# A change to a kernel

A Trainium2 kernel in Tile. Each change is traced through the code before it is run; then its result is given, and at the end why.

## The inputs

From the reference program:

~~~python
D_MODEL = 1024
BATCH = 1
SEQ = 1024
DEPTH = 2
N_MIXERS = 4
DN_ALPHA = (2.0 * DEPTH) ** 0.25
DN_BETA = (8.0 * DEPTH) ** -0.25
LN_EPS = 1e-5
GDN_HEADS = 8
GDN_DK = D_MODEL // GDN_HEADS
GDN_DV = D_MODEL // GDN_HEADS
GDN_CONV = 4
GDN_CHUNK = 64
RET_HEADS = 4
RET_DK = D_MODEL // RET_HEADS
RET_DV = 2 * D_MODEL // RET_HEADS
RET_CHUNK = 128
RET_ROPE_BASE = 10000.0
GMLP_CHUNK = 128
GMLP_WIDTH = 2 * D_MODEL
GMLP_GROUPS = 8
SB_HEADS = 16
SB_DH = D_MODEL // SB_HEADS
SB_BLOCK = 128
FFN_HIDDEN = ((8 * D_MODEL // 3 + 255) // 256) * 256
FFN_CONV = 3
kernel_name = 'hybrid_interleaved_gdn_ret_gmlp_sb_trunk'
F32 = jnp.float32
_drawn_inputs = setup_inputs
def setup_inputs(seed: int = 0) -> dict:
    key = jax.random.key(seed)
    ks = jax.random.split(key, 32)
    D, F = D_MODEL, FFN_HIDDEN
    def nrm(i, shape, scale):
        return jax.random.normal(ks[i], shape, F32) * scale
    gdn_qkv = 2 * GDN_HEADS * GDN_DK + GDN_HEADS * GDN_DV
    gdn_in = gdn_qkv + GDN_HEADS * GDN_DV + 2 * GDN_HEADS
    ret_in = 2 * RET_HEADS * RET_DK + 2 * RET_HEADS * RET_DV
    a_vals = jax.random.uniform(ks[14], (GDN_HEADS,), F32, 1.0, 16.0)
    dt = jnp.exp(jax.random.uniform(ks[15], (GDN_HEADS,), F32, math.log(1e-3), math.log(1e-1)))
    return {
        'x': nrm(0, (BATCH, SEQ, D), 1.0),
        'c': nrm(1, (BATCH, D), 1.0),
        'cond_w': nrm(2, (D, D), D ** -0.5),
        'cond_b': nrm(3, (D,), 0.01),
        'ada_w': nrm(4, (DEPTH, D, 6 * D), 0.1 * D ** -0.5),
        'ada_b': nrm(5, (DEPTH, 6 * D), 0.01),
        'ln_g': 1.0 + nrm(6, (DEPTH, 2, D), 0.02),
        'ln_b': nrm(7, (DEPTH, 2, D), 0.02),
        'ffn_up': nrm(8, (DEPTH, D, 2 * F), D ** -0.5),
        'ffn_conv_w': nrm(9, (DEPTH, FFN_CONV, F), FFN_CONV ** -0.5),
        'ffn_conv_b': nrm(10, (DEPTH, F), 0.01),
        'ffn_down': nrm(11, (DEPTH, F, D), DN_BETA * F ** -0.5),
        'gdn_w_in': nrm(12, (D, gdn_in), D ** -0.5),
        'gdn_conv_w': nrm(13, (GDN_CONV, gdn_qkv), GDN_CONV ** -0.5),
        'gdn_a_log': jnp.log(a_vals),
        'gdn_dt_bias': dt + jnp.log(-jnp.expm1(-dt)),
        'gdn_norm_w': 1.0 + nrm(16, (GDN_DV,), 0.02),
        'gdn_w_out': nrm(17, (GDN_HEADS * GDN_DV, D), DN_BETA * (GDN_HEADS * GDN_DV) ** -0.5),
        'ret_w_in': nrm(18, (D, ret_in), D ** -0.5),
        'ret_w_out': nrm(19, (RET_HEADS * RET_DV, D), DN_BETA * (RET_HEADS * RET_DV) ** -0.5),
        'gmlp_w_in': nrm(20, (D, 2 * GMLP_WIDTH), D ** -0.5),
        'gmlp_ln_g': 1.0 + nrm(21, (GMLP_WIDTH,), 0.02),
        'gmlp_ln_b': nrm(22, (GMLP_WIDTH,), 0.02),
        'gmlp_w_s': nrm(23, (GMLP_GROUPS, GMLP_CHUNK, GMLP_CHUNK), GMLP_CHUNK ** -0.5),
        'gmlp_b_s': 1.0 + nrm(24, (GMLP_GROUPS, GMLP_CHUNK), 0.01),
        'gmlp_w_out': nrm(25, (GMLP_WIDTH, D), DN_BETA * GMLP_WIDTH ** -0.5),
        'sb_w_in': nrm(26, (D, 3 * D), D ** -0.5),
        'sb_w_out': nrm(27, (D, D), DN_BETA * D ** -0.5),
    }
def setup_inputs(seed=0):
    import zlib
    import numpy as np
    out = dict(_drawn_inputs(seed))
    spreads = {}
    factors = {'cond_b': 32.393, 'ada_b': 4.77, 'ffn_conv_b': 8.0, 'gdn_norm_w': 22.961}
    for name, (base, spread) in spreads.items():
        noise = np.random.default_rng([zlib.crc32(name.encode()), seed]).standard_normal(out[name].shape)
        drawn = base * np.exp(spread * noise) if base else spread * noise
        out[name] = __import__('jax').numpy.asarray(drawn.astype(out[name].dtype))
    for name, factor in factors.items():
        out[name] = (out[name] * factor).astype(out[name].dtype)
    return out
~~~

## The kernel

This version passes the check below. Parts that the changes do not touch are left out, as marked.

~~~python
import math
from contextlib import ExitStack, nullcontext
import numpy as np
import concourse.bass as bass
from concourse import mybir
from concourse._compat import with_exitstack
F32 = mybir.dt.float32
F32R = mybir.dt.float32r
AF = mybir.ActivationFunctionType
ALU = mybir.AluOpType
AX = mybir.AxisListType
P = 128
D = 1024
S = 1024
KT = D // P
HALF = 512
NCH = S // P
GH = 8
RH = 4
# ... lines 20 to 23 left out
ALPHA = 4.0 ** 0.25
BAL = {"r11": 0, "r12": 0, "r22": 0, "rS1": 0, "rS2": 0, "rS3": 0, "rS4": 0, "rw21": 0, "rwT1": 0, "rwT2": 0, "rwT3": 0, "rwT4": 0, "rn": 0, "rh": 1, "011": 0, "012": 0, "022": 0, "0S1": 0, "0S2": 0, "0S3": 0, "0S4": 0, "0w21": 0, "0wT1": 0, "0wT2": 0, "0wT3": 0, "0wT4": 0, "0n": 1, "0h": 0, "f11": 0, "f12": 0, "f22": 0, "fS1": 0, "fS2": 0, "fS3": 0, "fS4": 0, "fw21": 0, "fwT1": 0, "fwT2": 0, "fwT3": 0, "fwT4": 0, "fn": 1, "fh": 0, "gw": 99, "gh": 0, "gn": 3, "b1": 0, "b2": 0, "b3": 0, "b4": 0, "bT": 0, "ba": 0, "rw11": 0, "rw22": 0, "0w11": 0, "0w22": 0, "fw11": 0, "fw22": 0}
LN_EPS = 1e-5
@with_exitstack
def trunk_kernel(ctx: ExitStack, tc, A):
    nc = tc.nc
    pe, act, dve, pool, sp = nc.tensor, nc.scalar, nc.vector, nc.gpsimd, nc.sync
    cp = ctx.enter_context(tc.tile_pool(name="cp", bufs=1))
    sb = ctx.enter_context(tc.tile_pool(name="sb", bufs=1))
# ... lines 33 to 39 stand in the diff
        if tag in ("qkv", "auh"):
            return tl(tag, [P, HALF], dt, name), tl(tag, [P, HALF], dt, name)
        t = tl(tag, [P, 2, HALF], dt, name)
        return t[:, 0], t[:, 1]
    def ct(name, shape, dt=F32):
        return cp.tile(shape, dt, tag=name, name=name)
    def acc_tile():
        return ps.tile([P, HALF], F32, tag="acc", name="acc", bufs=4)
    def mm_tile():
        return ps.tile([P, HALF], F32, tag="mm", name="mm", bufs=2)
    def sc_tile():
        return ps.tile([P, HALF], F32, tag="sc", name="sc", bufs=2)
    def acc4():
        return [acc_tile(), acc_tile(), acc_tile(), acc_tile()]
# ... lines 54 to 57 left out
    def v4(ap):
        return ap.rearrange("p (c f) -> p c f", f=P)
    def flat(ap):
        return ap.rearrange("p a b -> p (a b)")
    def hs(half):
        return slice(half * HALF, (half + 1) * HALF)
    xs = [dr.tile([S, D], F32, tag=f"xs{i}", name=f"xs{i}") for i in range(3)]
    oTd = [dr.tile([GH, P, S], F32, tag="oTd0", name="oTd0")]
    def split(dst_h, dst_l, src, eng=dve):
        act.activation(dst_h, src, AF.Copy)
# ... lines 68 to 73 left out
    def load_w(src, tags=("wh", "wl"), raw="wr", eng=dve):
        wr = tl(raw, [P, D])
        anchor["w"] = sp.dma_start(wr, src)
        wh = tl(tags[0], [P, D], F32R, name="wh")
        wl = tl(tags[1], [P, D], F32R, name="wl")
        split(wh, wl, wr, eng)
        return kn(wh), kn(wl)
    def mm3(acc, w, k, hl, first, last, mm=pe.matmul):
        wh, wl = w
        mm(acc, wl[:, k], hl[0], start=first, stop=False)
        mm(acc, wh[:, k], hl[1], start=False, stop=False)
        mm(acc, wh[:, k], hl[0], start=False, stop=last)
    bg, pend = [], []
    bg_ps = [None]
    bg_tag = ["wr"]
    def bg_step(tile=mm_tile):
# ... lines 90 to 92 left out
        while pend and (pend[0][0] <= 0 or not bg):
            pend.pop(0)[1]()
            if not bg:
                break
        if bg:
            nxt = bg.pop(0)()
            if nxt:
                pend.append(list(nxt))
    rowq, rowp = [], []
    def row_step():
        if rowp:
            rowp.pop()()
        if rowq:
            nxt = rowq.pop(0)()
            if nxt:
                rowp.append(nxt[1])
    def gemm_feat(src, hT_, step=True):
        w = load_w(src)
        accs = [acc_tile() for _ in hT_]
# ... lines 112 to 114 left out
        if step:
            bg_step(acc_tile)
        return accs
    cT = ct("cT", [P, KT])
    sp.dma_start(cT, A["cT"])
    dtb = ct("dtb", [P, GH])
    sp.dma_start(dtb, A["gdn_dt_bias"].to_broadcast([P, GH]))
    nea = ct("nea", [P, GH])
    sp.dma_start(nea, A["gdn_a_log"].to_broadcast([P, GH]))
    act.activation(nea, nea, AF.Exp)
# ... lines 125 to 127 left out
    mhalf = ct("mhalf", [P, NCH])
    pool.memset(mhalf, -0.5)
    phalf = ct("phalf", [P, NCH])
    pool.memset(phalf, 0.5)
    def col_sum(a, n, tile):
        pt = tile()
# ... lines 134 to 160 left out
    pt = col_sum(a0, NV, mm_tile)
# ... lines 162 to 177 left out
    def bg_ada(i, j, kind):
        box = {}
        def unit(nh, kp):
            wr = tl(bg_tag[0], [P, 2, HALF], name="mvw")
# ... lines 182 to 220 left out
    def fold(i, which, ln_idx):
# ... lines 222 to 224 left out
        scale = ct(f"fs{i}{which}", [P, KT])
# ... lines 226 to 230 left out
    def build_one(tag, xts, scale, shift, f, eng=dve):
        pt = mm_tile()
# ... lines 233 to 235 left out
        act.activation(tmp, pt, AF.Identity, bias=shift[:, f:f + 1], scale=scale[:, f:f + 1])
# ... lines 237 to 239 left out
    def build_hT(tag, xts, scale, shift, fr=range(KT)):
        return [build_one(tag, xts, scale, shift, f) for f in fr]
    def load_row(src, half, t, key=None, tag="lane"):
# ... lines 243 to 258 left out
    def proj_ln(half, nk, get_hl, wsrc, xsrc, G, key=None, final=None, hooks=(), per=2, tag="lane", done=None):
# ... lines 260 to 267 left out
        def mmt(acc, t, hl, w, kk, first, last):
            sl = slice(t * P, (t + 1) * P)
            wh, wl = w
# ... lines 271 to 274 left out
        for nh in range(2):
            accs = acc4()
            tail = []
# ... lines 278 to 355 left out
    def ln_hooks(half, xts, tag, vecs2, out, dst, key, npool=0):
# ... lines 357 to 360 left out
    def build_T(B, xts, scale, shift, tags):
        tags = dict(zip(("T1", "T2", "T3", "T4", "22"), tags))
        tags["12"] = tags["T1"]
        for nm in tags:
            B[nm] = [None] * 4
        def put(nm, k, src, eng=dve):
# ... lines 367 to 389 left out
        def rest():
            for k in range(4):
                t1, b22 = raw[k]
# ... lines 393 to 404 left out
    norm_w = vcol("norm_w")
# ... lines 406 to 414 left out
        act.activation(oh, acc, AF.Copy, scale=w[:, 3:4])
# ... lines 416 to 419 left out
    feats = {}
    ssq = {}
# ... lines 422 to 424 left out
        for half in range(2):
# ... lines 426 to 441 left out
    first = [None, GH, GH + 1, 0]
# ... lines 443 to 447 left out
    def load_first(n):
        ti = first[n]
# ... lines 450 to 494 left out
    xT = {}
    def turn(half, f):
        pt = mm_tile()
# ... lines 498 to 548 left out
        xT[0, f] = turn(0, f)
# ... lines 550 to 582 left out
    def first_out(n, half, acc):
        ti = first[n]
        if ti is None:
            t = tl("cv", [P, 516], name="ab")
            act.activation(t[0:AB, 0:HALF], acc[0:AB], AF.Copy)
            abh.append(t)
            return
        if half == 0:
            feats[ti] = two("qkv", F32, "qkv")
        prevs[ti] = conv_half(ti, acc, half, feats[ti], prevs.get(ti))
    for half in range(2):
# ... lines 594 to 596 left out
    act.activation(m_lowr, m_low, AF.Copy)
    def c64(name, dt=F32):
        return ct(name, [P, NCH, GH], dt)
    U, DT, R, St = {}, {}, {}, {}
# ... lines 601 to 604 left out
    events = {}
# ... lines 606 to 612 left out
    def pm(out, lhsT, rhs, start=True, stop=True, cost=0.216):
        pq(pe.matmul(out, lhsT, rhs, start=start, stop=stop), cost)
    def ptr(out, src):
        pq(pe.transpose(out, src, ident), 0.109)
    def after_ev(*names):
        return ("ev", names)
    def emit(name, lat=0.0):
        events[name] = clk[0] + lat
    def run(todo):
        pin[0] = None
        live_streams = [[pr, g, 0.0, None] for pr, g in todo]
        while live_streams:
            best = None
            nxt = None
            for s in live_streams:
                if s[3] is not None:
# ... lines 629 to 631 left out
                    elif all(n in events for n in s[3]):
                        s[2], s[3] = max(events[n] for n in s[3]), None
# ... lines 634 to 638 left out
                elif nxt is None or s[2] < nxt:
                    nxt = s[2]
            if best is None:
                assert nxt is not None, [(s[1].__name__, s[1].gi_frame.f_lineno, s[3], free) for s in live_streams]
# ... lines 643 to 647 left out
            elif isinstance(r, list):
                live_streams += [[pr, g, clk[0], None] for pr, g in r]
            elif isinstance(r, tuple):
                best[3] = r[1]
            elif callable(r):
                best[3] = r
            else:
                best[2] = clk[0] + r
    def fx(ti, n):
# ... lines 657 to 663 stand in the diff
        free[tag] -= n
    def give(tag, n):
        free[tag] += n
    g64, beta, sp1, negc = [c64(nm) for nm in ("g64", "beta", "sp1", "negc")]
    gh64, gl64 = c64("gh64", F32R), c64("gl64", F32R)
    eg = ct("eg", [P, 3, NCH, GH])
    egc, edl, egl = eg[:, 0], eg[:, 1], eg[:, 2]
    def gates():
        for q4 in range(2):
            pt = mm_tile()
            for c in range(4):
                pq(pe.transpose(pt[:, c * P:c * P + AB], abh[q4][0:AB, c * P:(c + 1) * P], ident[0:AB, 0:AB]), 0.109)
            pv = v4(pt)
            cs = slice(q4 * 4, (q4 + 1) * 4)
            ab = tl("sm2", [P, 4, 2 * GH], name="ab")
            dve.tensor_copy(ab, pv[:, :, 0:2 * GH])
            dve.tensor_tensor(ab, pv[:, :, 2 * GH:4 * GH], ab, ALU.add)
            dve.tensor_tensor(g64[:, cs], ab[:, :, 0:GH], bm(dtb, 4), ALU.add)
            dve.tensor_copy(beta[:, cs], ab[:, :, GH:2 * GH])
            yield 0.0
        act.activation(beta, beta, AF.Sigmoid)
        dve.tensor_scalar(sp1, g64, -1.0, None, ALU.mult)
        dve.tensor_tensor(sp1, sp1, g64, ALU.min)
        act.activation(sp1, sp1, AF.Exp)
        act.activation(sp1, sp1, AF.Ln, bias=1.0)
        dve.tensor_scalar(g64, g64, 0.0, None, ALU.max)
        dve.tensor_add(g64, g64, sp1)
        dve.tensor_tensor(g64, g64, bm(nea, NCH), ALU.mult)
        dve.tensor_copy(gh64, g64)
        dve.tensor_sub(gl64, g64, gh64)
        emit(("g",), LAT["g1"])
        yield LAT["g1"]
        pt = mm_tile()
        for j, m in enumerate((m_incl, m_low, ones)):
            pm(pt[:, j * 64:(j + 1) * 64], m, flat(g64), cost=0.12)
        act.activation(eg.rearrange("p a c h -> p (a c h)"), pt[:, 0:192], AF.Exp)
        dve.tensor_scalar(negc, egc, -1.0, None, ALU.mult)
    Ld = dr.tile([GH, P, S], F32, tag="Ld", name="Ld")
    mneg = ct("mneg", [P, P])
    dve.tensor_scalar(mneg, m_incl, 1e30, -1e30, ALU.mult, ALU.add)
    def decay(h):
        for q4 in range(2):
            yield from take("t2", 2)
            gm = [tl("t2", [P, 4, P], F32R, name="gm") for _ in range(2)]
# ... lines 708 to 733 stand in the diff
            for q4 in range(2):
                yield LAT["kk"]
                pt = mm_tile()
                for c in range(4):
                    ks = fx(GH + h, q4 * 4 + c)
                    pm(pt[:, c * P:(c + 1) * P], ks, ks)
                for c in range(4):
                    n = q4 * 4 + c
                    junk = tl("S", [P, P], name="jk")
                    dve.scalar_tensor_tensor(junk, pt[:, c * P:(c + 1) * P], 1.0, ident, ALU.mult, ALU.mult,
                                             accum_out=sk[:, n:n + 1])
                qs = q4s(q4)
                dve.tensor_scalar(sk[:, qs], sk[:, qs], 1e-6, None, ALU.add)
                dve.reciprocal(cj[h][:, qs], sk[:, qs])
                dve.tensor_tensor(cj[h][:, qs], cj[h][:, qs], beta[:, qs, h], ALU.mult)
                if q4:
                    pool.tensor_tensor(ir[h], sk, phalf, ALU.pow)
                for c in range(4):
                    n = q4 * 4 + c
# ... lines 753 to 759 stand in the diff
                bs = slice(32 * b, 32 * b + 32)
                act.activation(X[bs, :, hh * 8:hh * 8 + 8].rearrange("p i c -> p c i"), U[h][bs, :, bs], AF.Copy)
        yield from take("lane", 2)
        yield LAT["X"]
        Y = tl("lane", [P, 32, 32], name="Y")
        dve.transpose(flat(Y), flat(X))
        T = tl("lane", [P, 32, 32], name="T")
        pool.memset(T, 0.0)
        pool.memset(flat(T)[:, 0:1024:33], 1.0)
        tmp = tl("fs", [P, 256], name="fs")
        for j in range(31):
            ni, nj = 31 - j, j + 1
            tv = tmp[:, 0:ni * nj].rearrange("p (i j) -> p i j", j=nj)
            dve.tensor_tensor(tv, bc(Y[:, j + 1:, j], nj), bm(T[:, j, 0:nj], ni), ALU.mult)
            ts_ = T[:, j + 1:, 0:nj]
            dve.tensor_tensor(ts_, ts_, tv, ALU.subtract)
            if j % 3 == 2:
                yield LAT["fs"]
        RX = tl("lane", [P, 32, 32], name="RX")
        dve.transpose(flat(RX), flat(T))
        TP = tl("lane", [P, 32, 32], name="TP")
        act.activation(TP, T.rearrange("p i j -> p j i"), AF.Copy)
        TX = tl("lane", [P, 32, 32], name="TX")
# ... lines 783 to 789 stand in the diff
    def dx_(h, n):
# ... lines 791 to 802 stand in the diff
            ch = slice(cx + hh * 8, cx + hh * 8 + 8)
            pool.memset(T0[0:32, hh, :, 32:64], 0.0)
            for b in range(3):
                bs = slice(32 * b, 32 * b + 32)
                cs = slice(32, 64) if b == 1 else slice(0, 32)
                act.activation(T0[bs, hh, :, cs], TX[bs, :, ch].rearrange("p i c -> p c i"), AF.Copy)
        for hh, h in enumerate(heads):
            R[h] = two("auh", F32, "R")
            for q4 in range(2):
                Rv = v4(R[h][q4])
                pool.memset(Rv, 0.0)
                ch = slice(cx + hh * 8 + q4 * 4, cx + hh * 8 + q4 * 4 + 4)
                for b in range(4):
                    bs = slice(32 * b, 32 * b + 32)
                    src = RX[bs, :, ch].rearrange("p i c -> p c i")
                    if b < 2:
# ... lines 819 to 826 stand in the diff
        xa = tl("t2", [P, HALF], name="xa")
        for o in (0, 64):
            l3, h3 = slice(o, o + 32), slice(o + 32, o + 64)
            for hh, h in enumerate(heads):
                for n in range(NCH):
                    c0 = hh * 256 + 32 * n
                    pm(pa[h3, c0:c0 + 32], U[h][l3, n, h3], T0[l3, hh, n, 0:32], cost=0.028)
        for o in (0, 64):
            act.activation(xa[o + 32:o + 64], pa[o + 32:o + 64], AF.Copy)
        yield LAT["t1"]
        pb = mm_tile()
        for o in (0, 64):
            l3, h3 = slice(o, o + 32), slice(o + 32, o + 64)
            for hh, h in enumerate(heads):
                for n in range(NCH):
                    c0 = hh * 256 + 32 * n
                    pm(pb[l3, c0:c0 + 32], xa[h3, c0:c0 + 32], rx(h, n)[h3, h3], cost=0.028)
                    if o == 0:
                        pm(pb[h3, c0:c0 + 32], rx(h, n)[h3, h3], xa[h3, c0:c0 + 32], cost=0.028)
        for hh, h in enumerate(heads):
            pv = pb[:, hh * 256:hh * 256 + 256].rearrange("p (c f) -> p c f", f=32)
            dve.tensor_scalar(T0[32:64, hh, :, 0:32], pv[32:64], -1.0, None, ALU.mult)
            for o in (64, 0):
                l3, h3 = slice(o, o + 32), slice(o + 32, o + 64)
                for q4 in range(2):
                    dve.tensor_scalar(v4(R[h][q4])[l3, :, h3], pv[l3, q4s(q4)], -1.0, None, ALU.mult)
        give("t2", 1)
        yield LAT["t2"]
        yield from take("t2", 2)
        xb = {}
        for hh, h in enumerate(heads):
            pa = mm_tile()
            xb[h] = tl("t2", [P, HALF], name="xb")
            for n in range(NCH):
                pm(pa[hi, 64 * n:64 * n + 64], U[h][lo, n, hi], T0[lo, hh, n], cost=0.056)
            act.activation(xb[h][hi], pa[hi], AF.Copy)
        emit(("Ufree", p))
        give("lane", 1)
        yield LAT["t3"]
        for h in heads:
            pb = mm_tile()
            for n in range(NCH):
                pm(pb[lo, 64 * n:64 * n + 64], xb[h][hi, 64 * n:64 * n + 64], rx(h, n)[hi, hi], cost=0.056)
            pv = pb.rearrange("p (c f) -> p c f", f=64)
            for q4 in range(2):
                dve.tensor_scalar(v4(R[h][q4])[lo, :, hi], pv[lo, q4s(q4)], -1.0, None, ALU.mult)
        give("t2", 2)
# ... lines 874 to 883 stand in the diff
                yield LAT["mm"]
        emit(("v", p))
# ... lines 886 to 892 stand in the diff
                yield LAT["mm"]
# ... lines 894 to 916 stand in the diff
            dve.tensor_tensor(t, t, pt, ALU.mult)
            emit(("D", h, q4), LAT["D"])
            yield LAT["mm"]
# ... lines 920 to 950 stand in the diff
                    dve.scalar_tensor_tensor(Sn, S0, egl[:, n, h:h + 1], p5, ALU.mult, ALU.add)
                S0 = Sn
            if n % 4 == 0:
                yield after_ev(("D", h, n // 4))
            pm(p3, dx_(h, n), w)
            if n == 0:
                act.activation(vn, p3, AF.Copy)
            else:
                dve.tensor_add(vn, vn, p3)
            if n == 3 or n == NCH - 1:
                give("auh", 1)
# ... lines 962 to 971 stand in the diff
        so = tl("sm2", [P, 4], name="so")
        act.activation(d, o, AF.Square)
        dve.tensor_reduce(so, d, AX.X, ALU.add)
        dve.scalar_tensor_tensor(so, so, 1.0 / P, ssq[h][:, qs], ALU.mult, ALU.add)
# ... lines 976 to 1023 stand in the diff
                for half in range(2):
                    sp.dma_start(feats[ti][half], qd[ti, :, hs(half)])
                emit(("f", ti), LAT["ld"])
                continue
            if kind == "h":
                if ti > 1:
                    acc = acc_tile()
                    for k in range(KT):
# ... lines 1032 to 1037 stand in the diff
                    emit(("f", first[ti]), LAT["fv"])
                continue
            w = load_w(A["gdn_wz" if kind == "z" else "gdn_wqkv"][ti])
            prev = None
            if kind != "z":
                feats[ti] = []
            if kind == "s":
                yield from take("xT", 1)
                away.append(ti)
                oq = two("xT", F32, "oq")
            for half in range(2):
                if kind == "c":
                    yield from take("qkv", 1)
                acc = acc_tile()
                for k in range(KT):
                    mm3(acc, w, k, hT[half][k], k == 0, k == KT - 1, pm)
                    yield 0.0
                if kind != "z":
                    feats[ti].append(tl("qkv", [P, HALF], name="qkv") if kind == "c" else oq[half])
                    prev = conv_half(ti, acc, half, feats[ti], prev)
                    if kind == "s":
                        act.dma_start(qd[ti, :, hs(half)], feats[ti][half])
                else:
                    cv = tl("cv", [P, 516], name="sg")
                    act.activation(cv[:, 0:HALF], acc, AF.Silu)
                    act.dma_start(zd[ti, :, hs(half)], cv[:, 0:HALF])
            if kind != "z":
                if ti < GH:
                    yield [(0.2, ssq_late(ti))]
                elif kind == "s":
                    give("xT", 1)
# ... lines 1069 to 1090 stand in the diff
        raws = []
        for k in range(n):
            gs = []
            if k in early:
                g = tl("aux", [P, S], name="zg")
                sp.dma_start(g, zd[k])
                gs = [g[:, hs(hf)] for hf in range(2)]
                bg_step()
            else:
                accs = gemm_feat(units[k], hT)
                for hf in range(2):
                    cv = tl("cv", [P, 516], name="sg")[:, 0:HALF]
                    act.activation(cv, accs[hf], AF.Silu)
                    gs.append(cv)
            raw = held.get(k) or two(tags[k], F32, "raw")
            for hf in range(2):
                if k not in held:
                    anchor["x", mixer] = sp.dma_start(raw[hf], oTd[mixer][k][:, hs(hf)])
                dve.tensor_tensor(raw[hf], raw[hf], gs[hf], ALU.mult)
            raws.append(raw)
        return raws
    def out_hl(raws):
        done = {}
        def get(half, k):
            hl = done.pop((half, k), None)
            if hl is None:
                hl = two("hTb", F32R, "hl")
                split(hl[0], hl[1], raws[k][half])
                if len(raws) == GH:
# ... lines 1120 to 1122 left out
    def c_of(q, a, b):
        if b is None:
            return a
        dve.tensor_tensor(b, a, b, ALU.add)
        return b
    def strassen(hT0, xts, scale, shift, items, tags=("hTb", "hTb", "qkv", "qkv", "aux"), direct=False, late=()):
# ... lines 1129 to 1133 left out
        held = {}
        def side(n, s):
            out = []
            for u in items[n][:2]:
                w = held.pop(u.offset, None) or load_w(u)
                if n == 0 and s == 0:
                    held[u.offset] = w
                X = acc_tile()
                for i, b in enumerate((("11", "21"), ("12", "22"))[s]):
                    for k in range(4):
                        mm3(X, w, k + 4 * i, B[b][k], i == 0 and k == 0, i == 1 and k == 3)
                out.append(X)
            return out
        ahead, sinks = {}, {}
        for n in (1, 0):
            X = side(n, 0)
            if direct:
                sinks[n] = items[n][2]()
                for i in range(2):
                    sinks[n](2 * i, X[i], None)
                continue
            if n:
                t = tl("xT", [P, 2, HALF], name="ah")
                ahead[n] = [t[:, 0], t[:, 1]]
            else:
                ahead[n] = [tl("cv", [P, 516], name="ah")[:, 0:HALF] for _ in range(2)]
            for t, x in zip(ahead[n], X):
                act.activation(t, x, AF.Copy)
        rest = build_T(B, xts, scale, shift, tags)
        def block(src):
            n = nblk[0]
            nblk[0] += 1
            t = tl(("wh", "wl")[n % 2], [P, 2, HALF], F32R, name="wb")
            split(t[:, 0], t[:, 1], src)
            return kn(t[:, 0]), kn(t[:, 1])
        def prod(src, b, onto=None):
            w = block(src)
            if onto is None:
                nacc[0] += 1
                acc = (acc_tile, acc_tile, sc_tile)[nacc[0] % 3]()
# ... lines 1174 to 1178 left out
        def psub(x, y, op=ALU.subtract):
            t = mm_tile()
            dve.tensor_tensor(t, x, y, op)
            return t
        def drain(n):
            for _ in range(min(n, len(late))):
                late.pop(0)()
        def wino(n, sink):
# ... lines 1187 to 1196 left out
            X = prod(a11, "11")
            p1 = copy_of(X)
            s1 = psub(a21, a22, ALU.add)
            sink(0, prod(a12, "21"), p1)
            s2 = psub(s1, a11)
# ... lines 1202 to 1207 left out
            s3 = psub(a11, a21)
# ... lines 1209 to 1224 left out
        for n in range(2):
# ... lines 1226 to 1230 left out
            X = side(n, 1)
# ... lines 1232 to 1256 left out
    def proj_gen(nj, ablk, wsrc, slots, xsrc, G, final, ln_next, tag, ltags, dst, key, mm=pe.matmul, gate=None):
        bal = {nm: BAL[ltags[4] + nm] for nm in ABLK + ("w11", "w21", "w22", "wT1", "wT2", "wT3", "wT4", "n", "h")}
        pa = [tl("aux", [P, 2, HALF], name="pa") for _ in range(4)]
        p1 = [pa[t // 2][:, t % 2] for t in range(4)]
        p5 = [pa[2 + t // 2][:, t % 2] for t in range(4)]
        u2 = []
        box = {}
        C, X, R = {}, {}, {}
# ... lines 1265 to 1402 left out
        for st in steps[:ahead]:
            load_b(*st)
        hooks = []
        for p, (an, bn, fin, side, fresh) in enumerate(prods):
# ... lines 1407 to 1412 left out
            tail = []
# ... lines 1414 to 1472 left out
    def layer_tail(i, mix, wout, xsrc, x_mid, x_out, ln_next, final):
        sc2, sh2 = fold(i, 1, 2 * i)
        if i == 0:
            bg_ada(0, 5, "row")
            bg_tag[0] = "xT"
# ... lines 1478 to 1486 left out
            bg_tag[0] = "wr"
# ... lines 1488 to 1490 left out
        bg_gain(2 * i, x_mid, xg[i + 1], "xT")
# ... lines 1492 to 1499 left out
        up = A["ffn_up"][i]
        late = []
        def pair_items(fp):
            g, o = [], {}
            def gate_start():
                g.extend(tl("lane", [P, D], name="g") for _ in range(2))
                def gate(q, a, b):
                    dst = g[q // 2][:, hs(q % 2)]
                    if b is None:
                        act.activation(dst, a, AF.Copy)
                    else:
                        dve.tensor_tensor(dst, a, b, ALU.add)
                return gate
            def conv_q(q):
# ... lines 1514 to 1516 left out
                t = tl("qkv", [P, HALF], name="o")
                act.activation(t, gv[:, hs(hf)], AF.Copy, scale=w[:, 2:3])
                for j in (1, 2):
# ... lines 1520 to 1522 left out
                    dve.scalar_tensor_tensor(tv, gv[:, c0 - j:c1 - j], w[:, 2 - j:3 - j], tv, ALU.mult, ALU.add)
# ... lines 1524 to 1531 left out
            def store(nm, q):
                sp.dma_start(ad[fp, ABLK.index(nm)], o[q])
            def up_start():
                seen = []
                def gated(q, a, b):
                    while q not in o:
                        late.pop(0)()
                    c = a
                    if b is not None:
                        dve.tensor_tensor(c, a, b, ALU.add)
# ... lines 1542 to 1545 left out
                    if len(seen) == 4:
                        for d, x, y, op, nm in ((1, 1, 3, ALU.add, "S1"), (0, 1, 0, ALU.subtract, "S2"),
                                                (2, 2, 0, ALU.subtract, "S4"), (3, 3, 0, ALU.subtract, "S3")):
                            def one(d=d, x=x, y=y, op=op, nm=nm):
                                (dve if fp == 0 else pool).tensor_tensor(o[d], o[x], o[y], op)
                                store(nm, d)
# ... lines 1552 to 1558 left out
        while rowq or rowp:
            row_step()
        slots = {"c": "hTa", "x": "qkv"}
        gb2 = gain_rows(3, ("mid", i), "hTb") if final else None
        return proj_st(proj_gen(NF // 2, ablk_of(ad, "qkv"), A["ffn_down"][i], slots, xg[i + 1], rows[i, 5],
                       (gb2, x_out) if final else None, ln_next, "hTb", ("hTb", "hTa", 8, 6, "f") if final else ("qkv", "hTa", 8, 4, "0"), x_out, ("out", i)))
    g1 = two("auh", F32, "g1")
    for nh in range(2):
        pt = mm_tile()
        for c in range(4):
            dg = tl("S", [P, P], name="dg")
            dve.tensor_scalar(dg, ident, vecs[0, 2][:, nh * 4 + c:nh * 4 + c + 1], None, ALU.mult)
# ... lines 1571 to 1577 stand in the diff
            while bg or pend:
                bg_step()
            fbox["f"] = fold(1, 0, 1)
        return fbox["f"]
    h0, xts = layer_tail(0, raws, A["gdn_wout"], xin, xs[0], xs[1], next0, False)
    dmask = tl("lane", [P, RH * P], name="dm")
    with after(("out", 0)):
        pool.dma_start(dmask, A["dm"])
    zeta = vcol("zeta")
    gamma_c = [float(np.exp(np.float32(P) * np.log(np.float32(1.0) - np.float32(2.0) ** np.float32(-5.0 - h))))
               for h in range(RH)]
    cs = {}
    def trig(h, j):
        key = j or ("q", h)
        if key not in cs:
            cs[key] = [two("auh", F32, "trig") for _ in range(2)]
            for i, t in enumerate(cs[key]):
                for hf in range(2):
                    sp.dma_start(t[hf], (A["trig"][i] if j else A["trigq"][h, i])[:, hs(hf)])
        return cs[key]
    qd = dr.tile([2, RH, 2, P, S], F32, tag="qd", name="qd")
    gd = dr.tile([16, P, S], F32, tag="gd", name="gd")
    od = dr.tile([8, 7, P, HALF], F32, tag="od", name="od")
    def rope_item(h, j):
        def start():
            c = {}
            def sink(q, a, b):
# ... lines 1605 to 1610 left out
                m = tl("lane", [P, 2, HALF], name="rm")
# ... lines 1612 to 1617 left out
                for d, x in enumerate((x1, x2)):
                    act.dma_start(qd[j, h, d][:, hs(hf)], x)
            return sink
        u = 8 * j + 2 * h
        return A["ret_wqk"][u], A["ret_wqk"][u + 1], start, None
    def gate_item(u):
        def start():
            def sink(q, a, b):
                c = c_of(q, a, b) if b is not None else tl("cv", [P, 516], name="sg")[:, 0:HALF]
                act.activation(c, a if b is None else c, AF.Silu)
                act.dma_start(gd[u + q // 2][:, hs(q % 2)], c)
            return sink
        return A["ret_wg"][u], A["ret_wg"][u + 1], start, None
# ... lines 1631 to 1633 left out
    mixed = [(ropes if q == "r" else gates_).pop(0) for q in "rrgrgrrgrgrrgg"]
    B = strassen(h0, xts, sc_r, sh_r, [gate_item(0), gate_item(2)] + mixed, ("hTa", "aux", "qkv", "qkv", "hTa"), True)
    hT = [h0, []]
    xlo = []
    for t in range(4):
        x = tl("cv", [P, 516], name="xlo")[:, 0:HALF]
        r0 = HALF + t * P
        with after(("out", 0)):
            sp.dma_start(x, xs[1][r0:r0 + P, 0:HALF])
        xlo.append(x)
    hT[1] = build_hT("hTa", xlo, sc_r, sh_r, range(4)) + B["22"]
    def ret_v(h, half):
        accs = acc4()
        for kp in range(4):
            wh, wl = load_w(A["ret_wv"][h, kp])
            for kk in range(2):
                kt = kp * 2 + kk
                hl = hT[half][kt]
                ns = slice(kk * 4, kk * 4 + 4)
                for t in range(4):
                    ts_ = slice(t * P, (t + 1) * P)
                    pm(accs[t], hl[1][:, ts_], wh[:, ns], start=(kt == 0), stop=False)
                    pm(accs[t], hl[0][:, ts_], wl[:, ns], start=False, stop=False)
                    pm(accs[t], hl[0][:, ts_], wh[:, ns], start=False, stop=(kt == KT - 1))
                    yield 0.0
            bg_step()
        for t in range(4):
            yield from take("qkv", 2)
            vv = two("qkv", F32R, "vv")
            split(vv[0], vv[1], accs[t])
            va[h].append(vv)
        emit(("rv", h, half), RL["v"])
    def ret_front(h, n, q, k):
# ... lines 1667 to 1669 left out
        pk = mm_tile()
        p1 = pk[:, 2 * P:3 * P]
        for j in range(2):
            pm(p1, kh[j][:, s4], qh[j][:, s4], start=(j == 0), stop=(j == 1))
# ... lines 1674 to 1685 left out
    def core(h):
# ... lines 1687 to 1694 left out
        for n in range(NCH):
# ... lines 1696 to 1698 left out
            Sn = None
            if n < NCH - 1:
                kz = r["kz"]
                Sn = tl("lane", [P, 2, HALF], name="Sr")
                for j in range(2):
                    js = slice(j * P, (j + 1) * P)
                    p2 = sc_tile()
# ... lines 1706 to 1715 left out
            po = sc_tile()
# ... lines 1717 to 1728 left out
    def ret_back(h, n, po):
        st = tl("st", [P, 2, 6], name="rst")
# ... lines 1731 to 1735 left out
        on = tl("t2", [P, HALF], name="on")
# ... lines 1737 to 1741 left out
        pt = mm_tile()
        for j in range(4):
            ptr(pt[:, j * P:(j + 1) * P], on[:, j * P:(j + 1) * P])
        ot = tl("cv", [P, 516], name="ot")[:, 0:HALF]
# ... lines 1746 to 1759 left out
        for a, nm in enumerate(("11", "12")):
            sp.dma_start(pv[:, a], blk(nm))
        act.dma_start(blk("22"), ov[:, 1])
        for d, x, y, op, nm in ((ov[:, 0], ov[:, 0], ov[:, 1], ALU.add, "S1"), (pv[:, 0], ov[:, 0], pv[:, 0], ALU.subtract, "S2"),
                                (pv[:, 1], pv[:, 1], pv[:, 0], ALU.subtract, "S4"), (ov[:, 1], ov[:, 1], pv[:, 0], ALU.subtract, "S3")):
# ... lines 1765 to 1782 left out
        slots = {"c": "hTb", "x": "hTb"}
# ... lines 1784 to 1869 left out
def kernel(**inputs):
# ... lines 1871 to 1874 left out
    arrays, A = {}, {}
    for name, a in _layout({k: np.asarray(v) for k, v in inputs.items()}).items():
        a = np.ascontiguousarray(a)
        arrays[f"in_{name}"] = a
        A[name] = nc.dram_tensor(f"in_{name}", a.shape, mybir.dt.from_np(a.dtype), kind="ExternalInput").ap()
    A["out"] = nc.dram_tensor("out_0_dram", (S, D), F32, kind="ExternalOutput").ap()
# ... lines 1881 to 1884 left out
~~~

## The check

Each version is built for the chip and then run in the instruction-level simulator with its race detector on. The run must end, and the outputs must be finite and agree with the reference within bounds. A version can fail by a data race, a semaphore race, a deadlock, NaN or inf, wrong values, a read of memory that it has not written, or a refusal by the build. The simulator fills memory that was never written with NaN and refuses most reads of bytes that still belong to an earlier tile. Tile gives a tile its slot at its first write; tiles of one tag take their slots in the order in which the code first writes them, while other ready work may be reordered; a deadlock over slots is found when the kernel is built.

## Change 1, to the kernel above

~~~diff
--- before.py
+++ after.py
@@ -33,7 +33,7 @@
     ps = ctx.enter_context(tc.tile_pool(name="ps", bufs=4, space=bass.MemoryType.PSUM))
     dr = ctx.enter_context(tc.tile_pool(name="dr", bufs=1, space=bass.MemoryType.DRAM))
     BUFS = {"hTa": 8, "hTb": 8, "qkv": 20, "aux": 4, "auh": 8, "lane": 4, "cv": 4, "ada": 1,
-            "wr": 2, "wh": 2, "wl": 2, "t2": 3, "sm": 14, "sm2": 6, "st": 8, "s8": 6, "S": 4, "qx": 3, "fs": 1, "xT": 2}
+            "wr": 2, "wh": 2, "wl": 2, "t2": 3, "sm": 14, "sm2": 6, "st": 8, "s8": 6, "S": 6, "qx": 3, "fs": 1, "xT": 2}
     def tl(tag, shape, dt=F32, name=None):
         return sb.tile(shape, dt, tag=tag, name=name or tag, bufs=BUFS[tag])
     def two(tag, dt=F32, name=None):
@@ -657,7 +657,7 @@
         return feats[ti][n // 4][:, n % 4 * P:(n % 4 + 1) * P]
     def q4s(q4):
         return slice(q4 * 4, (q4 + 1) * 4)
-    free = {"qkv": 20 - 2 * (len(first) - 1), "lane": 4, "aux": 4, "auh": 8, "t2": 3, "xT": 2}
+    free = {"qkv": 20 - 2 * (len(first) - 1), "lane": 4, "aux": 0, "auh": 8, "t2": 3, "xT": 2}
     def take(tag, n):
         while free[tag] < n:
             yield lambda: free[tag] >= n
@@ -708,26 +708,29 @@
             for t, g in zip(gm, (gh64, gl64)):
                 pool.tensor_tensor(t, bm(m_incl, 4), bc(g[:, q4s(q4), h], P), ALU.mult)
             yield LAT["gm"]
-            pt = mm_tile()
+            pt = acc_tile() if h > 3 else sc_tile()
             pm(pt, m_lowr, gm[1], start=True, stop=False)
             pm(pt, m_lowr, gm[0], start=False, stop=True)
             dve.tensor_tensor(U[h][:, q4s(q4)], v4(pt), bm(mneg, 4), ALU.add)
             give("t2", 2)
-    def uhome(h):
-        return "xT" if h in (4, 5) else "aux"
-    def t_decay(h):
-        yield after_ev(("g",), ("DD", h - 1), ("M", h // 4 - 1))
-        yield from take(uhome(h), 1)
-        U[h] = tl(uhome(h), [P, NCH, P], name="U")
-        yield from decay(h)
-        act.activation(flat(U[h]), flat(U[h]), AF.Exp)
-        sp.dma_start(Ld[h], flat(U[h]))
-        emit(("DD", h))
+    def t_decay(p):
+        yield after_ev(("g",), ("DD", p - 1), ("T", p // 2 - 1))
+        for h in pairs[p]:
+            yield from take("aux", 1)
+            U[h] = tl("aux", [P, NCH, P], name="U")
+            yield from decay(h)
+        yield LAT["mm"]
+        for h in pairs[p]:
+            act.activation(flat(U[h]), flat(U[h]), AF.Exp)
+            sp.dma_start(Ld[h], flat(U[h]))
+        emit(("DD", p), LAT["exp"])
     def t_path(g):
-        heads = pairs[2 * g] + pairs[2 * g + 1]
+        heads = quads[g]
         X = None
+        if g:
+            yield after_ev(*[("Sh", h) for h in quads[g - 1]])
         for hh, h in enumerate(heads):
-            yield after_ev(("f", GH + h), ("DD", h))
+            yield after_ev(("f", GH + h), ("DD", h // 2))
             sk = tl("sm", [P, NCH], name="sk")
             cj[h] = tl("sm", [P, NCH], name="cj")
             ir[h] = tl("sm", [P, NCH], name="ir")
@@ -753,7 +756,6 @@
                     dve.scalar_tensor_tensor(U[h][:, n], pt[:, c * P:(c + 1) * P], cj[h][:, n:n + 1],
                                              U[h][:, n], ALU.mult, ALU.mult)
             if X is None:
-                yield after_ev(("T0", 2 * g - 1))
                 yield from take("lane", 1)
                 X = tl("lane", [P, 32, 32], name="X")
             for b in range(4):
@@ -783,7 +785,6 @@
         dve.transpose(flat(TX), flat(TP))
         RTX[g] = (RX, TX)
         give("lane", 1)
-        emit(("Tq", g))
         emit(("T", g), LAT["T"])
     def rx(h, n):
         return R[h][n // 4][:, n % 4 * P:n % 4 * P + P]
@@ -791,12 +792,11 @@
         return DT[h, n // 4][:, n % 4 * P:n % 4 * P + P]
     def t_chain(p):
         heads = pairs[p]
-        yield after_ev(("T", p // 2), ("Dt", p - 1))
+        yield after_ev(("T", p // 2))
         RX, TX = RTX[p // 2]
         cx = p % 2 * 16
         yield from take("auh", 4)
         yield from take("lane", 1)
-        emit(("T0", p))
         T0 = tl("lane", [P, 2, NCH, 64], name="T0")
         lo, hi = slice(0, 64), slice(64, 128)
         for hh, h in enumerate(heads):
@@ -819,8 +819,9 @@
                         act.activation(Rv[bs, :, bs], src, AF.Copy)
                     else:
                         pool.tensor_copy(Rv[bs, :, bs], src)
-        if cx:
+        if ("T0", p ^ 1) in events:
             give("lane", 2)
+        emit(("T0", p))
         yield LAT["T0"]
         yield from take("t2", 1)
         pa = mm_tile()
@@ -874,10 +875,10 @@
         emit(("R", p), LAT["mm"])
     def prep(p):
         heads = pairs[p]
-        yield after_ev(("Tq", p // 2), *[("f", 2 * GH + h) for h in heads])
+        yield after_ev(("T", p // 2), *[("f", 2 * GH + h) for h in heads])
         for q4 in range(2):
             for h in heads:
-                pt = mm_tile()
+                pt = acc_tile()
                 for c in range(4):
                     ptr(pt[:, c * P:(c + 1) * P], fx(2 * GH + h, q4 * 4 + c))
                 dve.tensor_tensor(v4(feats[2 * GH + h][q4]), v4(pt), bc(ir[h][:, q4s(q4)], P), ALU.mult)
@@ -886,7 +887,7 @@
         yield after_ev(("Ufree", p))
         for h in heads:
             for q4 in range(2):
-                pt = mm_tile()
+                pt = acc_tile()
                 for c in range(4):
                     ptr(pt[:, c * P:(c + 1) * P], fx(GH + h, q4 * 4 + c))
                 dve.tensor_tensor(U[h][:, q4s(q4)], v4(pt), bc(edl[:, q4s(q4), h], P), ALU.mult)
@@ -894,23 +895,17 @@
         emit(("kd", p))
     def dt_half(p, q4):
         heads = pairs[p]
-        if q4 == 0:
-            yield after_ev(("Tq", p // 2), ("M", p - 1))
-            yield from take("lane", 1)
-            t = tl("lane", [P, 2, HALF], name="DT")
-            tiles = [t[:, 0], t[:, 1]]
-        else:
-            yield after_ev(("Tq", p // 2), ("S", p - 1))
-            yield from take("auh", 2)
-            emit(("Dt", p))
-            tiles = [tl("auh", [P, HALF], name="DT") for _ in range(2)]
+        home = ("lane", "xT")[q4]
+        yield after_ev(*((("R", p),) if q4 else (("T0", p | 1), ("T0", p & 2))))
+        yield from take(home, 1)
+        tiles = two(home, F32, "DT")
         for h, t in zip(heads, tiles):
             DT[h, q4] = t
             sp.dma_start(t, Ld[h][:, hs(q4)])
         yield LAT["ld"]
         for h, t in zip(heads, tiles):
             yield after_ev(("f", h))
-            pt = mm_tile()
+            pt = acc_tile()
             for c in range(4):
                 n = q4 * 4 + c
                 pm(pt[:, c * P:(c + 1) * P], fx(GH + h, n), fx(h, n))
@@ -920,31 +915,30 @@
     def vrx(h, n):
         return fx(2 * GH + h, n)
     def scan(p, h):
-        yield after_ev(("R", p), ("v", p), ("kd", p), ("Sh", h - 2))
+        yield after_ev(("R", p & 2), ("R", p), ("v", p), ("kd", p))
+        home = "t2" if p % 2 else "qx"
         S0 = None
         for n in range(NCH):
-            pc, po = sc_tile(), acc_tile()
-            p1, p2, p5 = [pc[:, i * P:(i + 1) * P] for i in range(3)]
-            p3, p4 = [po[:, i * P:(i + 1) * P] for i in range(2)]
+            pc = mm_tile() if p % 2 else sc_tile()
+            p1, p2, p5, p4 = [pc[:, i * P:(i + 1) * P] for i in range(4)]
+            p3 = p1
             vn = vrx(h, n)
-            if n == 0:
-                u = vn
-            else:
+            if n:
                 pm(p1, fx(GH + h, n), S0)
                 if n == 1:
                     yield after_ev(("f", h))
                 pm(p4, fx(h, n), S0)
-                u = tl("S", [P, P], name="u")
-                dve.scalar_tensor_tensor(u, p1, negc[:, n, h:h + 1], vn, ALU.mult, ALU.add)
-                act.activation(vn, p4, AF.Copy, scale=egc[:, n, h:h + 1])
+                dve.scalar_tensor_tensor(vn, p1, negc[:, n, h:h + 1], vn, ALU.mult, ALU.add)
                 yield LAT["s1"]
-            pm(p2, rx(h, n), u)
+            pm(p2, rx(h, n), vn)
             w = tl("S", [P, P], name="w")
             act.activation(w, p2, AF.Copy, scale=cj[h][:, n:n + 1])
+            if n:
+                act.activation(vn, p4, AF.Copy, scale=egc[:, n, h:h + 1])
             yield LAT["s2"]
             if n < NCH - 1:
                 pm(p5, U[h][:, n], w)
-                Sn = tl("qx", [P, P], name="Sn")
+                Sn = tl(home, [P, P], name="Sn")
                 if n == 0:
                     dve.tensor_copy(Sn, p5)
                 else:
@@ -962,10 +956,10 @@
                 yield [(0.5, tail(p, h, n // 4))]
             if n < NCH - 1:
                 yield LAT["s3"]
-        give(uhome(h), 1)
+        give("aux", 1)
         emit(("Sh", h))
-        if all(("Sh", g) in events for g in pairs[p]):
-            emit(("S", p))
+        if p % 2 and all(("Sh", g) in events for g in pairs[p]):
+            give("lane", 2)
     def tail(p, h, q4):
         qs = q4s(q4)
         o, d = v4(feats[2 * GH + h][q4]), v4(DT[h, q4])
@@ -976,48 +970,39 @@
         pool.tensor_tensor(so, so, mhalf[:, 0:4], ALU.pow)
         dve.tensor_tensor(o, o, bc(so, P), ALU.mult)
         yield LAT["tail"]
-        pt = mm_tile()
+        pt = acc_tile()
         for c in range(4):
             ptr(pt[:, c * P:(c + 1) * P], o[:, c])
-        if p < 3:
-            act.activation(d, v4(pt), AF.Copy, scale=norm_w)
-            act.dma_start(oTd[0][h, :, hs(q4)], flat(d))
-        else:
-            if h not in kept:
-                yield from take("aux", 1)
-                kept[h] = two("aux", F32, "ot")
-            act.activation(kept[h][q4], pt, AF.Copy, scale=norm_w)
-        give("qkv", 3)
+        act.activation(d, v4(pt), AF.Copy, scale=norm_w)
+        act.dma_start(oTd[0][h, :, hs(q4)], flat(d))
+        give("qkv", 2 if p % 2 else 3)
         emit(("tail", h, q4))
-        if q4 == 1:
-            give("auh", 1)
-        elif all(("tail", g, 0) in events for g in pairs[p]):
-            give("lane", 1)
-            emit(("M", p))
+        if all(("tail", g, q4) in events for g in pairs[p]):
+            give(("lane", "xT")[q4], 1)
     bg_ada(0, 4, "col")
     bg_ada(0, 3, "col")
     bg_ada(0, 2, "col")
-    kept = {}
     zd = dr.tile([GH, P, S], F32, tag="zd", name="zd")
     def ssq_late(ti):
         yield LAT["ssq"]
         ssq_tile(ti, ptr)
         if ti in away:
             give("xT", 1)
+            emit(("st", ti))
         else:
             emit(("f", ti), 1.0)
     qd = dr.tile([3 * GH, P, S], F32, tag="qd", name="qd")
     away = []
-    def filler(items, zs, qs):
-        items = list(items)
-        while items or zs:
-            short = not items or (items[0][0] == "c" and free["qkv"] < 2)
-            if short and qs and items and free["xT"]:
-                kind, ti = "s", qs.pop(0)
-            elif short and zs:
-                kind, ti = "z", zs.pop(0)
-            else:
-                kind, ti = items.pop(0)
+    def load_q(p):
+        for h in pairs[p]:
+            yield after_ev(("st", h), ("T0", p), ("T0", p - 1))
+            yield from take("lane", 1)
+            feats[h] = two("lane", F32, "q")
+            for half in range(2):
+                sp.dma_start(feats[h][half], qd[h, :, hs(half)])
+            emit(("f", h), LAT["ld"])
+    def filler(items):
+        for kind, ti in items:
             if kind == "c" and ti in away:
                 yield from take("qkv", 2)
                 feats[ti] = two("qkv", F32, "qkv")
@@ -1032,6 +1017,7 @@
                         mm3(acc, ws[ti], k, hT[1][k], k == 0, k == KT - 1, pm)
                         yield 0.0
                     first_out(ti, 1, acc)
+                    give("aux", 2)
                 if first[ti] < GH:
                     yield [(0.2, ssq_late(first[ti]))]
                 else:
@@ -1069,22 +1055,22 @@
                 else:
                     emit(("f", ti), LAT["fv"])
             bg_step(acc_tile)
-    LAT = {"kk": 3.05, "ld": 1.14, "g1": 17.30, "gm": 2.50, "mm": 1.81, "T": 4.98, "X": 3.38, "fs": 4.4, "T0": 5.00, "t1": 1.65, "t2": 2.35, "t3": 1.34, "D": 2.67, "s1": 1.60, "s2": 1.22, "s3": 1.26, "tail": 12.31, "ssq": 9.30, "fv": 2.85}
+    LAT = {"kk": 3.6, "exp": 3.2, "ld": 6.0, "g1": 12.0, "gm": 3.0, "mm": 2.2, "T": 6.0, "X": 3.4, "fs": 4.85, "T0": 5.5, "t1": 2.0, "t2": 3.3, "t3": 1.7, "D": 2.7, "s1": 1.9, "s2": 1.4, "s3": 1.8, "tail": 12.5, "ssq": 9.3, "fv": 4.0}
+    events["T", -1] = events["DD", -1] = 0.0
     pairs = [(2 * p, 2 * p + 1) for p in range(GH // 2)]
-    for nm in ("S", "T0", "Dt", "M"):
-        events[nm, -1] = 0.0
-    events["Sh", -1] = events["Sh", -2] = 0.0
     c, z = "c", "z"
     K, V = GH, 2 * GH
-    items = [("h", 1), ("h", 2), (c, K + 2), (c, K + 3), ("h", 3), (c, V), (c, V + 1), (c, 1), (c, V + 2), (c, V + 3),
-             (c, 2), (c, 3), (c, K + 4), (c, K + 5), (c, K + 6), (c, K + 7),
-             (c, V + 4), (c, V + 5), (c, 4), (c, 5), (c, V + 6), (c, V + 7), (c, 6), (c, 7)]
-    events["DD", -1] = 0.0
-    todo = [(-1.0, gates()), (9.0, filler(items, list(range(GH)), [2, 3, K + 4, K + 5, K + 6, K + 7]))] + [(h // 2 + 0.28, t_decay(h)) for h in range(GH)]
+    s = "s"
+    quads = [tuple(range(4)), tuple(range(4, 8))]
+    items = [("h", 1), ("h", 2), ("h", 3), (c, K + 2), (c, K + 3), (z, 0), (c, V), (c, V + 1), (c, V + 2), (c, V + 3), (c, 1),
+             (s, 2), (s, 3), (s, K + 4), (s, K + 5), (s, K + 6), (z, 1), (z, 2), (c, K + 4), (c, K + 5), (c, K + 6),
+             (c, K + 7), (s, 6), (s, 7), (c, V + 4), (c, V + 5), (c, V + 6), (c, V + 7), (c, 4), (c, 5),
+             (z, 3), (z, 4), (z, 5), (z, 6), (z, 7)]
+    todo = [(-1.0, gates()), (9.0, filler(items)), (0.3, t_path(0)), (2.3, t_path(1)), (0.9, load_q(1)), (2.9, load_q(3))]
     for p in range(4):
-        todo += [(p + 0.2, t_chain(p)), (p + 0.25, prep(p)), (p + 0.22, dt_half(p, 0)), (p + 0.24, dt_half(p, 1)),
-                 (p + 0.0, scan(p, pairs[p][0])), (p + 0.05, scan(p, pairs[p][1]))]
-    todo += [(2 * g + 0.3, t_path(g)) for g in range(2)]
+        q = p & 2
+        todo += [(q + 0.28, t_decay(p)), (q + 0.2, t_chain(p)), (q + 0.25, prep(p)), (q + 0.22, dt_half(p, 0)), (q + 0.24, dt_half(p, 1)),
+                 (q + 0.0 + p % 2 * 0.1, scan(p, pairs[p][0])), (q + 0.05 + p % 2 * 0.1, scan(p, pairs[p][1]))]
     run(todo)
     zearly = list(range(GH))
     def gate_phase(units, mixer, n, tags, early=(), held={}):
@@ -1571,7 +1557,7 @@
             pe.matmul(pt[:, c * P:(c + 1) * P], ones, dg, start=True, stop=True)
         act.activation(g1[nh], pt, AF.Copy)
     rows[0, 2] = g1
-    raws = gate_phase(A["gdn_wz"], 0, GH, ["qkv"] * GH, zearly, kept)
+    raws = gate_phase(A["gdn_wz"], 0, GH, ["qkv"] * GH, zearly)
     fbox = {}
     def next0():
         if not fbox:
~~~

### Trace

**Step 1. Inventory.**
- BUFS: tag "S" goes from 4 to 6. `free["aux"]` starts at 0.
- decay: `pt` moves from "mm" to "acc" (h > 3) or "sc".
- t_decay becomes per pair. U is always in "aux", and `uhome` is gone.
- t_path uses `quads` and waits for `("Sh", h)` of the earlier quad. The "T0" wait and the "Tq" event go.
- t_chain loses its "Dt" wait, and the lane give depends on `("T0", p ^ 1)`.
- prep and dt_half use "acc" banks. DT lives in "lane" and "xT".
- scan uses one PSUM tile per step. `p3 = p1`, u is folded into `vn`, and the state is in "t2" or "qx".
- tail drops `kept` and changes its gives.
- load_q is new, the filler is a fixed list, and `give("aux", 2)` is added.
- LAT, items, todo and the gate_phase call change.

**Step 2. Are all names and events defined?** `events["T", -1] = events["DD", -1] = 0.0` serves t_decay(0) and t_decay(1), whose `p // 2 - 1` is -1. Waits on "Tq", "M", "S" and "Dt" are gone with their emitters. `("st", h)` comes from ssq_late for tiles in `away`, and load_q asks for 2, 3, 6 and 7, all of which are "s" items. `quads` and `s` are assigned before `run(todo)`. `kept` has no printed reader left, since `held={}` is the default.

**Step 3. aux.** Start 0. Item ("h", 1) skips the `ti > 1` body. Items 2 and 3 each give 2, so the count reaches 4. U0 to U3 take four, and each scan returns one by `give("aux", 1)`. U4 to U7 take them again. Nothing in the path to h 2 and h 3 waits for U, so the first take is met. Where `ws` lives is left out. If it is not "aux", the zero start is only stricter.

**Step 4. qkv.** There are 20 halves, 6 held by the first tiles, so 14 are free. Items c K+2, K+3, V to V+3 and 1 take 14, leaving 0. Everything quad 0 still lacks is q2 and q3, which are "s" items and need no qkv. Tails return 3 for an even pair (q, k, v halves) and 2 for an odd pair (q is in lane): 2·6 + 2·4 = 20. Quad 1 takes K+4 to K+7 (8), V+4 to V+7 (8) and 4, 5 (4) = 20. This balances exactly.

**Step 5. lane.** There are 4. t_path takes 1 + 2 and gives 1, holding RX and TX. T0 of each pair brings it to 4. The second chain gives 2, because the first has already emitted "T0"; there is no yield between its tile and the emit. The other holders are DT(p, 0) twice and q twice, with T0 returned after "Ufree". Could load_q starve a chain? It waits for both T0 events of the quad, so it cannot. The two q lanes return at the end of the odd scans. t_path(1) waits for those scans, and its T0 tiles make 4 again.

**Step 6. xT.** There are 2. dt_half(0, 1) and dt_half(1, 1) could hold both before s 3 has run, and the second waits for `("f", 3)`. Is that a cycle? Pair 0 needs only f 0 and f 1, which precede s 2 in items. Its tails return one xT, and s 2 and s 3 then proceed. For quad 1, s 6 and s 7 stand before c K+7's successors; R(2) needs V-independent work only, and pair 2 again returns its xT without q6 or q7. No cycle.

**Step 7. auh.** Each chain takes 4, and each scan head gives 1 at n = 3 and 1 at n = 7, which is 4 per pair out of 8. DT no longer draws on it.

**Step 8. Scan arithmetic.** At n = 0, p2 = R·vn, w, p5, Sn; then `act.activation(vn, p3, AF.Copy)`. At n = 1, p1 = k·S0, p4 = q·S0, and vn becomes negc·p1 + vn in place. p2 reads it, then `act.activation(vn, p4, ...)` overwrites it after p2, a tracked write after read. p3 reuses p1's columns after p1 was consumed. Then vn += p3, the same sum as before. n = 7 skips the state. The matmuls in this bank are single start/stop groups in disjoint or finished columns, so bit clearing, as the Trainium skill's PSUM page describes it, loses no open sum. Each VectorE instruction takes at most one PSUM input: p1 with vn, p5 with S0.

**Step 9. PSUM slots.** Even scans hold two "sc", odd scans two "mm", each across yields. While scan(1) waits for `("D", h, 0)` holding both "mm" tiles, does anything leading to D need "mm"? dt_half uses acc_tile, the q load is a DMA and the projection is in "acc". The tile in ssq_tile is left out, but D reads no ssq value.

**Step 10. Tags "S" and "qx".** Four heads can each keep one `w` over a yield, and six slots cover that. The `jk` tiles of quad 1 come after all Sh of quad 0. "qx" holds two states plus one new, which is 3.

**Step 11. t2 without a take.** `home = "t2" if p % 2`: two live states and one new fill 3 slots, while `free["t2"]` does not count them. Chains: scan(1) waits for `("R", p & 2)` and R(1), so xa and xb of both chains are finished. The same holds for scan(3). t_path(1), and so chains 2 and 3, wait for Sh of quad 0. What remains is t_decay(2), which needs one aux, given at Sh of head 0. If heads 2 and 3 are then both before their n = 6 state, gm[0] takes the third slot, gm[1] waits for S0, and the next Sn stands behind gm[1]: a slot deadlock. Once both heads have their last state, those slots free through the p1 and p4 reads alone, and gm fits.

**Step 12. How large is that lag?** Both pairs have equal priority bases and their chains run abreast. Pair 1 may start later because q2 and q3 come through s 2, s 3 and load_q. From the LAT values, fs (ten yields of 4.85) plus the rest puts the scan start near 98 µs after K+3. The filler reaches q2 and q3 a little after that. The lag is a few steps of about 5.5 µs, near the n = 6 boundary. The printed lines do not settle it. The decay's move to `acc_tile() if h > 3` does keep its PSUM use clear of such overlapping scans.

**Step 13. DRAM and outputs.** Ld is written after exp and read by dt_half after T0, tracked by Tile. oTd is now written for all eight heads and read by gate_phase. The z items cover 0 to 7 once each, matching `zearly`.

**Step 14. Weighing.** Counts, values and events close. The riskiest new access is the uncounted t2 state in odd scans. Against chains it is closed by `("R", p & 2), ("R", p)`. Against t_decay(2) it rests on timing, and a slot deadlock at build is the first fault that could be met. The forecast is a pass, with a deadlock as the alternative.

Verdict before the run: it passes the check (chance of passing: 64 in 100).

### Result

The version deadlocked.

~~~text
DeadlockException: Deadlock detected!
Tile gm_3210 (needed by I-3212, InstTensorTensor from kernel.py::709) is waiting for a slot of tag 't2' of pool 'sb' (bufs=3); all of that tag's slots are held by Sn_3076, Sn_3079, gm_3209.
Tile wh_3455 (needed by I-3457, InstActivation from kernel.py::67) is waiting for a slot of tag 'wh' (without tag= or offset=, a tile's tag is its name) of pool 'sb' (bufs=2); all of that tag's slots are held by wh_3032, wh_3292.
Tile R_4629 (needed by I-4631, InstMemset from kernel.py::813) is waiting for a slot of tag 'auh' of pool 'sb' (bufs=8); all of that tag's slots are held by R_2113, R_2125, R_4584, R_4585, R_4596, R_4597, R_4617, R_4618.
Tile mvw_3766 (needed by I-3767, InstDMACopy from kernel.py::183) is waiting for a slot of tag 'wr' of pool 'sb' (bufs=2); all of that tag's slots are held by wr_3453, wr_3597.
If the tiles on a line above must be live at the same time, raise bufs= for their tag or give some of them another tag.
  line 1867, in kernel: with _tile.TileContext(nc, schedule_with_timeline_sim=True) as tc:
~~~

## Trying a fix

Step 11 found this fault. Sn_3076, Sn_3079 and gm_3209 hold all three `t2` slots, so gm_3210 waits, as the uncounted odd-scan states allow. The repair must order `t_decay(2)` after heads 2 and 3, the only `t2` states open then.

~~~diff
--- before.py
+++ after.py
@@ -715,5 +715,5 @@
             give("t2", 2)
     def t_decay(p):
-        yield after_ev(("g",), ("DD", p - 1), ("T", p // 2 - 1))
+        yield after_ev(("g",), ("DD", p - 1), ("T", p // 2 - 1), *[("Sh", h) for h in pairs[1] if p > 1])
         for h in pairs[p]:
             yield from take("aux", 1)
~~~

Both `gm` tiles of head 4 now follow every state of heads 2 and 3 in program order, so no later `Sn` stands behind them. `t_path(1)` already waits for those `Sh` events, so no cycle is added. The `wh`, `wr` and `auh` lines are likely consequences of the stalled scan. The risk is a second slot or timing fault that the first hid, especially in `xT` or PSUM; a pass is likelier. Chance of passing: 73 in 100.

The patched version passed the check.

The run confirms that ordering `t_decay(2)` after heads 2 and 3 ends the deadlock; the patched version was not run on a chip. The patch cures the fault. It puts that decay after the scans of heads 2 and 3 in the code, so none of it stands between their steps. Counting the states with `take` and `give` in `scan` should mend it too, so "must order" in the try is too strong. "no later `Sn`" is too wide: heads 6 and 7 write theirs later, after `t_path(1)`.

## Why change 1 failed

Tiles of one tag are first written in code order, so a tile whose write would free a slot must not queue behind one that needs that slot. `take("t2", 2)` guards only tiles that `free["t2"]` counts, and `scan` neither takes nor gives there. Two states and two `gm` tiles then ask for 4 slots of 3. In the starting kernel the states lived in "qx", so no `gm` shared their slots.

On a chip. The build stops while the instructions are being ordered, so no program exists and nothing reaches a chip.

The trace in hindsight. Step 11 found the exact cycle: "gm[0] takes the third slot, gm[1] waits for S0, and the next Sn stands behind gm[1]". Step 12 then let it go on timing, and step 14 ranked it below a pass.

Step 12 assumed a lag of "a few steps" lay "near the n = 6 boundary". By step 11's own condition, a lag of two steps is enough: one even head is past n = 7 while both odd heads still lack their n = 6 state. The code favours such a lag. Heads 2 and 3 get q only after the "s" items, `ssq_late` and `load_q`, and `("D", h, 0)` needs it already at n = 0. Before the patch nothing printed ordered `t_decay(2)` after the odd scans; the patched version does so through `("Sh", h)` of `pairs[1]`. The figure "near 98 µs" was not derived from a full sum.

The bases `q` are equal, as step 12 says, but it does not weigh the `p % 2 * 0.1` that the odd scans' entries of `todo` add to them.

Step 11 is also slightly narrow: head 1's scan may give the "aux" slot as well as head 0's. Step 6 gives a false reason, though no run reports the point. It says that pair 2 returns its "xT" slot "without q6 or q7", but `(c, V + 4)`, `(c, V + 5)`, `(c, 4)` and `(c, 5)`, which pair 2 needs, stand after `(s, 6), (s, 7)` in `items`, so the order there rests on the "s" items taking "xT" early enough. Step 9 is right that "D reads no ssq value", but it leaves out an order of the code: for heads 2 and 3 `("f", h)` comes from `load_q`, which waits for `("st", h)`, and that is emitted only after `ssq_tile`; the PSUM tile it uses is not printed. The recounts in steps 4 and 7 hold.

To carry over. When a change puts tiles into a tag that a hand-kept counter such as `free` guards, check that the new user takes and gives there. If it does not, look for enough slots for both users at once, or for an event that orders it against every counted user it could meet, and do not let estimated latencies stand in for either.
